# A change to a kernel

A Trainium2 kernel in Tile. Each change is traced through the code before it is run; then its result is given, and at the end why.

## The inputs

From the reference program:

~~~python
D_MODEL = 1024
BATCH = 1
SEQ = 512
DEPTH = 2
CHUNK = 64
N_MIXERS = 4
N_A = len(range(0, DEPTH, N_MIXERS))
N_B = len(range(1, DEPTH, N_MIXERS))
N_C = len(range(2, DEPTH, N_MIXERS))
N_D = len(range(3, DEPTH, N_MIXERS))
EPS = 1e-6
Q_BLOCK = 128
MLA_HEADS = 16
MLA_NOPE = 64
MLA_ROPE = 32
MLA_QK = MLA_NOPE + MLA_ROPE
MLA_V = 64
MLA_Q_RANK = 384
MLA_KV_RANK = 256
ROPE_BASE = 10000.0
ML_HEADS = 4
ML_QK = D_MODEL // 8
ML_V = D_MODEL // 4
GATE_CAP = 15.0
GLA_HEADS = 4
GLA_K = D_MODEL // 8
GLA_V = D_MODEL // 4
GLA_GATE_RANK = 16
GLA_TAU = 16.0
CONV_WIDTH = 31
D_FF = 4 * D_MODEL
kernel_name = 'hybrid_streaming_encoder_block'
~~~

The reference program's inputs, by name, type and shape:

~~~text
x: float32 [1, 512, 1024]
norm_mix: float32 [2, 1024]
norm_ffn: float32 [2, 1024]
mla_w_dq: float32 [1, 1024, 384]
mla_q_norm: float32 [1, 384]
mla_w_uq: float32 [1, 384, 1536]
mla_w_dkv: float32 [1, 1024, 288]
mla_kv_norm: float32 [1, 256]
mla_w_ukv: float32 [1, 256, 2048]
mla_q_gain: float32 [1, 96]
mla_k_gain: float32 [1, 96]
mla_w_o: float32 [1, 1024, 1024]
mlstm_w_in: float32 [1, 1024, 3072]
mlstm_w_if: float32 [1, 1024, 8]
mlstm_b_if: float32 [1, 8]
mlstm_head_norm: float32 [1, 1024]
mlstm_w_o: float32 [1, 1024, 1024]
gla_w_in: float32 [0, 1024, 3072]
gla_w_a1: float32 [0, 1024, 16]
gla_w_a2: float32 [0, 16, 512]
gla_b_a: float32 [0, 512]
gla_head_norm: float32 [0, 1024]
gla_w_o: float32 [0, 1024, 1024]
conv_w_pw1: float32 [0, 1024, 2048]
conv_b_pw1: float32 [0, 2048]
conv_w_dw: float32 [0, 31, 1024]
conv_b_dw: float32 [0, 1024]
conv_ln_g: float32 [0, 1024]
conv_ln_b: float32 [0, 1024]
conv_w_pw2: float32 [0, 1024, 1024]
conv_b_pw2: float32 [0, 1024]
ffn_w1: float32 [2, 1024, 4096]
ffn_w2: float32 [2, 4096, 1024]
~~~

## The kernel

This version passes the check below.

~~~python
import math
from contextlib import ExitStack
import numpy as np
import concourse.bass as bass
import concourse.tile as tile
from concourse import mybir
from concourse._compat import with_exitstack
F32 = mybir.dt.float32
F32R = mybir.dt.float32r
AF = mybir.ActivationFunctionType
ALU = mybir.AluOpType
AX = mybir.AxisListType
P = 128
T = 512
NB = T // P
D = 1024
KD = D // P
DFF = 4096
EPS = 1e-6
H = 16
NOPE = 64
ROPE = 32
QK = 96
VD = 64
QR = 384
KVR = 256
NP_ = H // 2
PAIR_W = 3 * 2 * QK + 2 * 2 * (NOPE + VD)
MH = 4
DK = 128
DV = 256
CAP = 15.0
WMAX = 1088
C_ID = 0
C_U = C_ID + P
C_L = C_U + P
C_MB = C_L + P
C_GQ = C_MB + P
C_GK = C_GQ + QK
C_BIF = C_GK + QK
C_NM = C_BIF + 2 * MH
C_NF = C_NM + 2 * KD
C_QN = C_NF + 2 * KD
C_KN = C_QN + 3
C_HN = C_KN + 2
C_END = C_HN + 8
@with_exitstack
def trunk(ctx: ExitStack, tc, a, yT, dbg=None):
    nc = tc.nc
    mult, add, sub, amax, amin, apow = ALU.mult, ALU.add, ALU.subtract, ALU.max, ALU.min, ALU.pow
    cp = ctx.enter_context(tc.tile_pool(name="cp", bufs=1))
    wp = ctx.enter_context(tc.tile_pool(name="wp", bufs=3))
    up = ctx.enter_context(tc.tile_pool(name="up", bufs=2))
    sp = ctx.enter_context(tc.tile_pool(name="sp", bufs=4))
    pp = ctx.enter_context(tc.tile_pool(name="pp", bufs=2, space=bass.MemoryType.PSUM))
    uid = [0]
    def nm(s):
        uid[0] += 1
        return f"{s}_{uid[0]}"
    def ps_mm():
        return pp.tile([P, 512], F32, tag="mm", bufs=3, name=nm("mm"))
    def ps_tp():
        return pp.tile([P, 512], F32, tag="tp", bufs=4, name=nm("tp"))
    def tmp(dt=F32):
        return up.tile([P, 512], dt, tag="t", bufs=8, name=nm("t"))
    def small(n=16):
        return sp.tile([P, 16], F32, tag="sm", bufs=24, name=nm("sm"))[:, :n]
    def big(dt):
        return up.tile([P, 4, 512], dt, tag="big", bufs=6, name=nm("big"))
    cst = cp.tile([P, C_END], F32, name="cst")
    def xtile():
        return up.tile([P, T], F32, tag="x", bufs=KD, name=nm("x"))
    def load_x():
        for m in range(KD):
            xs[m] = xtile()
            nc.sync.dma_start(xs[m], a["xT"][m])
    xs = {}
    nc.sync.dma_start(cst, a["const"])
    load_x()
    ident = cst[:, C_ID:C_ID + P]
    umask = cst[:, C_U:C_U + P]
    lmask = cst[:, C_L:C_L + P]
    mbig = cst[:, C_MB:C_MB + P]
    ones = cp.tile([P, P], F32, name="ones")
    nc.gpsimd.memset(ones, 1.0)
    nhalf = cp.tile([P, 16], F32, name="nhalf")
    nc.gpsimd.memset(nhalf, -0.5)
    phalf = cp.tile([P, 16], F32, name="phalf")
    nc.gpsimd.memset(phalf, 0.5)
    amask = cp.tile([P, T], F32, name="amask")
    nc.gpsimd.memset(amask, 0.0)
    nc.gpsimd.memset(amask[0:64, T - 64:T], -1e30)
    def load_w(src, n):
        raw = wp.tile([P, WMAX], F32, tag="wr", name=nm("wr"))
        nc.sync.dma_start(raw[:, :n], src)
        hi = wp.tile([P, WMAX], F32R, tag="wh", name=nm("wh"))
        lo = wp.tile([P, WMAX], F32R, tag="wl", name=nm("wl"))
        nc.scalar.copy(hi[:, :n], raw[:, :n])
        nc.vector.tensor_sub(lo[:, :n], raw[:, :n], hi[:, :n].bitcast(F32))
        return hi, lo
    def mm3(out, lh, ll, rh, rl, start, stop):
        nc.tensor.matmul(out, lhsT=lh, rhs=rh, start=start, stop=False)
        nc.tensor.matmul(out, lhsT=lh, rhs=rl, start=False, stop=False)
        nc.tensor.matmul(out, lhsT=ll, rhs=rh, start=False, stop=stop)
    def proj(out, w, off, stride, m, rhs):
        n = len(rhs)
        hi, lo = w
        for k in range(n):
            c = slice(off + k * stride, off + k * stride + m)
            mm3(out, hi[:, c], lo[:, c], rhs[k][0], rhs[k][1], k == 0, k == n - 1)
    def col_stat(sq, scale_ap, dim, with_root=False):
        ps = ps_tp()
        for t in range(NB):
            nc.tensor.matmul(ps[:, 2 * t:2 * t + 2], lhsT=sq[:, t * P:(t + 1) * P], rhs=ones[:, 0:2],
                             start=True, stop=True)
        return ps[:, 0:2 * NB].rearrange("p (t two) -> p t two", two=2)[:, :, 0]
    def rows(r):
        dg = tmp()
        for t in range(NB):
            nc.vector.tensor_scalar_mul(dg[:, t * P:(t + 1) * P], ident, r[:, t:t + 1])
        ps = ps_tp()
        nc.tensor.matmul(ps, lhsT=ones, rhs=dg, start=True, stop=True)
        return ps
    def xsplit(x, g, first, acc):
        hi = up.tile([P, T], F32R, tag="xg", bufs=2 * KD, name=nm("xgh"))
        lo = up.tile([P, T], F32R, tag="xg", bufs=2 * KD, name=nm("xgl"))
        nc.vector.tensor_scalar_mul(hi, x, g)
        nc.vector.scalar_tensor_tensor(lo, x, g, hi.bitcast(F32), op0=mult, op1=sub)
        if first:
            nc.scalar.activation(acc, x, AF.Square)
        else:
            sq = tmp()
            nc.scalar.activation(sq, x, AF.Square)
            nc.gpsimd.tensor_add(acc, acc, sq)
        return hi, lo
    def rms(acc, root=False):
        st = col_stat(acc, None, D)
        u = small(NB)
        nc.vector.tensor_scalar(u, st, 1.0 / D, EPS, op0=mult, op1=add)
        r = cp.tile([P, NB], F32, tag="rms", bufs=3, name=nm("r"))
        nc.gpsimd.tensor_tensor(r, u, nhalf[:, :NB], op=apow)
        if root:
            ri = cp.tile([P, NB], F32, tag="rms", bufs=3, name=nm("ri"))
            nc.gpsimd.tensor_tensor(ri, u, phalf[:, :NB], op=apow)
            return r, ri
        return r
    def rows_sb(r):
        ps = rows(r)
        R = up.tile([P, T], F32, tag="aR", bufs=1, name=nm("R"))
        nc.scalar.copy(R, ps)
        return R
    def prep(gcol):
        acc = up.tile([P, T], F32, tag="aR", bufs=1, name=nm("acc"))
        xg = [xsplit(xs[k], cst[:, gcol + k:gcol + k + 1], k == 0, acc) for k in range(KD)]
        return xg, acc
    def mla():
        xg, acc = prep(C_NM)
        A, B = big(F32R), big(F32R)
        Cq = [up.tile([P, T], F32R, tag="ck", bufs=2, name=nm("ck")) for _ in range(2)]
        cqh = [A[:, 0], A[:, 1], A[:, 2]]
        cql = [B[:, 0], B[:, 1], B[:, 2]]
        ckh = [A[:, 3], Cq[0]]
        ckl = [B[:, 3], Cq[1]]
        sqq = tmp()
        sqk = tmp()
        def zpiece(w, g, hi, lo, acc2, first):
            ps = ps_mm()
            proj(ps, w, 0, P, P, xg)
            nc.scalar.activation(hi, ps, AF.Copy, scale=g)
            nc.vector.scalar_tensor_tensor(lo, ps, g, hi.bitcast(F32), op0=mult, op1=sub)
            if first:
                nc.scalar.activation(acc2, ps, AF.Square)
            else:
                s2 = tmp()
                nc.scalar.activation(s2, ps, AF.Square)
                nc.gpsimd.tensor_add(acc2, acc2, s2)
        w = load_w(a["w_kr"], KD * ROPE)
        ps = ps_mm()
        proj(ps[0:ROPE], w, 0, ROPE, ROPE, xg)
        krT = tmp()
        nc.scalar.copy(krT[0:ROPE], ps[0:ROPE])
        for m in range(2):
            zpiece(load_w(a["w_dkv"][m], D), cst[:, C_KN + m:C_KN + m + 1], ckh[m], ckl[m], sqk, m == 0)
        rx = rms(acc)
        for m in range(3):
            zpiece(load_w(a["w_dq"][m], D), cst[:, C_QN + m:C_QN + m + 1], cqh[m], cql[m], sqq, m == 0)
        rx2 = small(NB)
        nc.vector.tensor_mul(rx2, rx, rx)
        def lat_scale(sq, dim):
            st = col_stat(sq, None, dim)
            u = small(NB)
            nc.vector.scalar_tensor_tensor(u, st, 1.0 / dim, rx2, op0=mult, op1=mult)
            u2 = small(NB)
            nc.vector.tensor_scalar(u2, u, EPS, 0.0, op0=add, op1=add)
            p_ = small(NB)
            nc.gpsimd.tensor_tensor(p_, u2, nhalf[:, :NB], op=apow)
            o = cp.tile([P, NB], F32, name=nm("ls"))
            nc.vector.tensor_mul(o, p_, rx)
            return o
        bsc = lat_scale(sqk, KVR)
        asc = lat_scale(sqq, QR)
        a2 = cp.tile([P, NB], F32, name="a2")
        nc.vector.scalar_tensor_tensor(a2, asc, 1.0 / QK, asc, op0=mult, op1=mult)
        b2 = cp.tile([P, NB], F32, name="b2")
        nc.vector.scalar_tensor_tensor(b2, bsc, 1.0 / QK, bsc, op0=mult, op1=mult)
        a1 = cp.tile([P, NB], F32, name="a1")
        nc.vector.tensor_scalar_mul(a1, asc, QK ** -0.5)
        gq = cst[:, C_GQ:C_GQ + QK]
        gk = cst[:, C_GK:C_GK + QK]
        gn = cp.tile([P, NOPE], F32, name="gn")
        nc.vector.tensor_mul(gn, gq[:, :NOPE], gk[:, :NOPE])
        krp = ps_tp()
        for t in range(NB):
            nc.tensor.transpose(krp[:, t * ROPE:(t + 1) * ROPE], krT[0:ROPE, t * P:(t + 1) * P], ident[0:ROPE, 0:ROPE])
        kr = cp.tile([P, NB, ROPE], F32, name="kr")
        nc.vector.tensor_copy(kr, krp[:, :NB * ROPE].rearrange("p (t r) -> p t r", t=NB))
        scr = tmp()
        rope = tmp()
        nc.sync.dma_start(rope[:, :2 * NB * ROPE], a["rope"])
        cosT = rope[:, :NB * ROPE].rearrange("p (b r) -> p b r", b=NB)
        sinT = rope[:, NB * ROPE:2 * NB * ROPE].rearrange("p (b r) -> p b r", b=NB)
        def sc4(n):
            return scr[:, n * NB * ROPE:(n + 1) * NB * ROPE].rearrange("p (t r) -> p t r", t=NB)
        krsq, kg, t1, t2 = (sc4(n) for n in range(4))
        nc.vector.tensor_mul(krsq, kr, kr)
        kss = small(NB)
        nc.vector.reduce_sum(kss, krsq, axis=AX.X)
        kre = cp.tile([P, NB], F32, name="kre")
        nc.vector.scalar_tensor_tensor(kre, kss, 1.0 / QK, rx2, op0=mult, op1=mult)
        nc.vector.tensor_scalar(kre, kre, EPS, 0.0, op0=add, op1=add)
        kk = cp.tile([P, NB, 2, ROPE], F32, name="kk")
        csg = cp.tile([P, NB, 2, ROPE], F32, name="csg")
        hf = ROPE // 2
        for t in range(NB):
            nc.gpsimd.tensor_mul(kg[:, t], kr[:, t], gk[:, NOPE:QK])
            nc.gpsimd.tensor_mul(csg[:, t, 0], cosT[:, t], gq[:, NOPE:QK])
            nc.gpsimd.tensor_mul(csg[:, t, 1], sinT[:, t], gq[:, NOPE:QK])
        nc.vector.tensor_scalar_mul(csg[:, :, 1, hf:], csg[:, :, 1, hf:], -1.0)
        nc.vector.tensor_mul(t1, kg, cosT)
        nc.vector.tensor_mul(t2, kg, sinT)
        nc.vector.tensor_sub(kk[:, :, 0, 0:hf], t1[:, :, 0:hf], t2[:, :, hf:])
        nc.vector.tensor_add(kk[:, :, 0, hf:], t1[:, :, hf:], t2[:, :, 0:hf])
        nc.vector.tensor_copy(kk[:, :, 1, 0:hf], kk[:, :, 0, hf:])
        nc.vector.tensor_copy(kk[:, :, 1, hf:], kk[:, :, 0, 0:hf])
        if dbg is not None and "kk" in dbg:
            nc.sync.dma_start(dbg["kk"], kk.rearrange("p a b c -> p (a b c)"))
        oT = []
        def vhead(v, t):
            return v[:, t, 0:2 * P].rearrange("p (h e) -> p h e", h=2)
        class Pair:
            pass
        def start_pair(g):
            S = Pair()
            S.f = {}
            S.p = [{}, {}]
            S.pT = [None, None]
            S.w = load_w(a["w_qkv"][g], PAIR_W)
            S.vth = up.tile([P, NB, DV + 2], F32R, tag="v", bufs=5, name=nm("vh"))
            S.vtl = up.tile([P, NB, DV + 2], F32R, tag="v", bufs=5, name=nm("vl"))
            for t in range(NB):
                nc.gpsimd.memset(vhead(S.vth.bitcast(F32), t)[:, :, VD:], 0.0)
                nc.gpsimd.memset(vhead(S.vtl.bitcast(F32), t)[:, :, VD:], 0.0)
            S.sq = sp.tile([P, 2, NB], F32, tag="scq", bufs=4, name=nm("scq"))
            return S
        def pair_tok(S, t):
            hi, lo = S.w
            ps = ps_mm()
            tk = slice(t * P, (t + 1) * P)
            NQ, NK = 2 * QK, 2 * (NOPE + VD)
            for k in range(3):
                c = slice(k * NQ, (k + 1) * NQ)
                mm3(ps[:, 0:NQ], cqh[k][:, tk], cql[k][:, tk], hi[:, c], lo[:, c], k == 0, k == 2)
            for k in range(2):
                c = slice(3 * NQ + k * NK, 3 * NQ + (k + 1) * NK)
                mm3(ps[:, NQ:NQ + NK], ckh[k][:, tk], ckl[k][:, tk], hi[:, c], lo[:, c], k == 0, k == 1)
            q = ps[:, 0:NQ].rearrange("p (h e) -> p h e", h=2)
            kv = ps[:, NQ:NQ + NK].rearrange("p (h e) -> p h e", h=2)
            kn, v = kv[:, :, 0:NOPE], kv[:, :, NOPE:]
            sq = tmp()
            sq_q = sq[:, 0:NQ].rearrange("p (h e) -> p h e", h=2)
            sq_k = sq[:, NQ:NQ + 2 * NOPE].rearrange("p (h e) -> p h e", h=2)
            nc.scalar.activation(sq_q, q, AF.Square)
            nc.scalar.activation(sq_k, kn, AF.Square)
            ss = small(4)
            nc.vector.reduce_sum(ss[:, 0:2], sq_q, axis=AX.X)
            nc.vector.reduce_sum(ss[:, 2:4], sq_k, axis=AX.X)
            u = small(4)
            nc.vector.tensor_scalar(u[:, 0:2], ss[:, 0:2], a2[:, t:t + 1], EPS, op0=mult, op1=add)
            nc.vector.tensor_scalar(u[:, 2:4], ss[:, 2:4], b2[:, t:t + 1], kre[:, t:t + 1], op0=mult, op1=add)
            r = small(4)
            nc.gpsimd.tensor_tensor(r, u, nhalf[:, 0:4], op=apow)
            nc.vector.tensor_scalar_mul(S.sq[:, :, t], r[:, 0:2], a1[:, t:t + 1])
            kb = small(2)
            nc.vector.tensor_scalar_mul(kb, r[:, 2:4], bsc[:, t:t + 1])
            kx = small(2)
            nc.vector.tensor_scalar_mul(kx, r[:, 2:4], rx[:, t:t + 1])
            f = up.tile([P, 4, P], F32, tag="t", bufs=8, name=nm("f"))
            nc.vector.tensor_mul(f[:, 0:2, 0:NOPE], q[:, :, 0:NOPE], gn.unsqueeze(1).broadcast_to([P, 2, NOPE]))
            for h in range(2):
                nc.vector.tensor_mul(f[:, h, NOPE:P].rearrange("p (c r) -> p c r", c=2),
                                     q[:, h, NOPE:QK].unsqueeze(1).broadcast_to([P, 2, ROPE]), csg[:, t])
                nc.vector.tensor_scalar_mul(f[:, 2 + h, 0:NOPE], kn[:, h], kb[:, h:h + 1])
                nc.gpsimd.tensor_scalar(f[:, 2 + h, NOPE:P], kk[:, t].rearrange("p c r -> p (c r)"),
                                        kx[:, h:h + 1], 0.0, op0=mult, op1=add)
            nc.scalar.activation(vhead(S.vth, t)[:, :, 0:VD], v, AF.Copy, scale=bsc[:, t:t + 1])
            nc.vector.scalar_tensor_tensor(vhead(S.vtl, t)[:, :, 0:VD], v, bsc[:, t:t + 1],
                                           vhead(S.vth.bitcast(F32), t)[:, :, 0:VD], op0=mult, op1=sub)
            S.f[t] = f
        def pair_qk(S, t):
            if t == 0:
                S.qkh, S.qkl = big(F32R), big(F32R)
            f = S.f.pop(t)
            tk = slice(t * P, (t + 1) * P)
            pt = ps_tp()
            for j in range(4):
                nc.tensor.transpose(pt[:, j * P:(j + 1) * P], f[:, j], ident)
            p4 = pt.rearrange("p (j e) -> p j e", j=4)
            nc.scalar.copy(S.qkh[:, :, tk], p4)
            nc.vector.tensor_sub(S.qkl[:, :, tk], p4, S.qkh.bitcast(F32)[:, :, tk])
        PT_OFF = [0, 512, 1024, 896]
        def score_mm(S, h, i):
            n = (i + 1) * P
            tk = slice(i * P, n)
            ps = ps_tp()
            mm3(ps[:, :n], S.qkh[:, h, tk], S.qkl[:, h, tk], S.qkh[:, 2 + h, :n], S.qkl[:, 2 + h, :n], True, True)
            if i == 0:
                S.mx = small(NB)
            S.p[h][i] = xtile()
            nc.vector.tensor_tensor_reduce(out=S.p[h][i][:, :n], in0=ps[:, :n], in1=amask[:, T - n:T], scale=1.0,
                                           scalar=-3e38, op0=add, op1=amax, accum_out=S.mx[:, i:i + 1])
        def softmax(S, h):
            sc = S.sq[:, h]
            nb, sm, rs = small(NB), small(NB), small(NB)
            nc.vector.scalar_tensor_tensor(nb, S.mx, -1.0, sc, op0=mult, op1=mult)
            for i in range(NB):
                p_ = S.p[h][i][:, :(i + 1) * P]
                nc.scalar.activation(p_, p_, AF.Exp, scale=sc[:, i:i + 1], bias=nb[:, i:i + 1],
                                     accum_out=sm[:, i:i + 1])
            nc.vector.reciprocal(rs, sm)
            for i in range(NB):
                p_ = S.p[h][i][:, :(i + 1) * P]
                nc.gpsimd.tensor_scalar(p_, p_, rs[:, i:i + 1], 0.0, op0=mult, op1=add)
        def p_bank(S, h, bank):
            if bank == 0:
                S.pT[h] = [up.tile([P, 1280], F32R, tag="pt", bufs=4, name=nm("pt")) for _ in range(2)]
            ph, pl = S.pT[h]
            pt = ps_tp()
            w_ = 0
            for j in ((0,), (1, 3), (2,))[bank]:
                for i in range(j, NB):
                    nc.tensor.transpose(pt[:, w_:w_ + P], S.p[h][i][:, j * P:(j + 1) * P], ident)
                    w_ += P
            c = slice(bank * 512, bank * 512 + w_)
            nc.scalar.copy(ph[:, c], pt[:, :w_])
            nc.vector.tensor_sub(pl[:, c], pt[:, :w_], ph[:, c].bitcast(F32))
        def pv(S, h, j):
            if h == 0 and j == 0:
                S.po = pp.tile([P, 512], F32, tag="po", bufs=1, name=nm("po"))
            ph, pl = S.pT[h]
            c = slice(64 * h, 64 * h + P)
            n = T - j * P
            o = PT_OFF[j]
            mm3(S.po[:, j * P:], S.vth[:, j, c], S.vtl[:, j, c], ph[:, o:o + n], pl[:, o:o + n],
                h == 0 and j == 0, h == 1 and j == NB - 1)
            if h == 1 and j == NB - 1:
                oh = up.tile([P, T], F32R, tag="xg", bufs=2 * KD, name=nm("oh"))
                ol = up.tile([P, T], F32R, tag="xg", bufs=2 * KD, name=nm("ol"))
                nc.scalar.copy(oh, S.po)
                nc.vector.tensor_sub(ol, S.po, oh.bitcast(F32))
                oT.append((oh, ol))
        ORDER = "T0 P0 S0 S1 T1 S2 S3 T2 X0 P1 V0 V1 X1 V2 V3".split()
        pairs = [start_pair(0)]
        for t in range(NB):
            pair_tok(pairs[0], t)
        pairs.append(start_pair(1))
        for t in range(NB):
            pair_qk(pairs[0], t)
        for t in range(2):
            pair_tok(pairs[1], t)
        for n in range(H + 1):
            for o in ORDER:
                c = int(o[1])
                if o[0] == "S" and n < H:
                    score_mm(pairs[n // 2], n % 2, c)
                    if c == NB - 1:
                        softmax(pairs[n // 2], n % 2)
                elif o[0] == "T" and n:
                    p_bank(pairs[(n - 1) // 2], (n - 1) % 2, c)
                elif o[0] == "V" and n:
                    pv(pairs[(n - 1) // 2], (n - 1) % 2, c)
                elif o[0] == "P":
                    g, t = (n + 3) // 2, 2 * ((n + 1) % 2) + c
                    if g < NP_:
                        if t == 0:
                            pairs.append(start_pair(g))
                        pair_tok(pairs[g], t)
                elif o[0] == "X":
                    g, t = (n + 2) // 2, 2 * (n % 2) + c
                    if g < NP_:
                        pair_qk(pairs[g], t)
        load_x()
        out_proj(a["w_oa"], oT)
    def out_proj(wsrc, rhs):
        for m in range(KD):
            ps = ps_mm()
            proj(ps, load_w(wsrc[m], D), 0, P, P, rhs)
            nc.vector.tensor_add(xs[m], xs[m], ps)
    def ffn(layer, last):
        xg, acc = prep(C_NF + layer * KD)
        R = rows_sb(rms(acc))
        for q in range(4):
            hh = [big(F32R) for _ in range(2)]
            hl = [big(F32R) for _ in range(2)]
            hs = []
            for m in range(8):
                ps = ps_mm()
                proj(ps, load_w(a["w1"][layer, q * 8 + m], D), 0, P, P, xg)
                z = tmp()
                nc.vector.scalar_tensor_tensor(z, ps, 0.0, R, op0=amax, op1=mult)
                nc.scalar.activation(z, z, AF.Square)
                h_, l_ = hh[m // 4][:, m % 4], hl[m // 4][:, m % 4]
                nc.gpsimd.tensor_scalar(h_, z, 1.0, 0.0, op0=mult, op1=add)
                nc.vector.tensor_sub(l_, z, h_.bitcast(F32))
                hs.append((h_, l_))
            for m in range(KD):
                ps = ps_mm()
                proj(ps, load_w(a["w2"][layer, q, m], D), 0, P, P, hs)
                nc.vector.tensor_add(xs[m], xs[m], ps)
                if last and q == 3:
                    nc.sync.dma_start(yT[m], xs[m])
    def mlstm():
        xg, acc = prep(C_NM + KD)
        r, ri = rms(acc, root=True)
        R = rows_sb(r)
        out_h = [big(F32R) for _ in range(2)]
        out_l = [big(F32R) for _ in range(2)]
        G = {}
        def gates(gps):
            g = cp.tile([P, NB, 2 * MH], F32, name="gates")
            for t in range(NB):
                nc.vector.scalar_tensor_tensor(g[:, t], gps[t], r[:, t:t + 1], cst[:, C_BIF:C_BIF + 2 * MH],
                                               op0=mult, op1=add)
            nc.scalar.activation(g, g, AF.Tanh, scale=1.0 / CAP)
            e = cp.tile([P, NB, MH], F32, name="g_e")
            nc.scalar.activation(e, g[:, :, MH:], AF.Exp, scale=-CAP)
            u = cp.tile([P, NB, MH], F32, name="g_u")
            nc.vector.tensor_scalar_add(u, e, 1.0)
            l_ = cp.tile([P, NB, MH], F32, name="g_l")
            nc.scalar.activation(l_, u, AF.Ln)
            d = cp.tile([P, NB, MH], F32, name="g_d")
            nc.vector.tensor_scalar_add(d, u, -1.0)
            nc.vector.reciprocal(d, d)
            nc.vector.tensor_mul(d, d, e)
            lf = cp.tile([P, NB, MH], F32, name="g_lf")
            nc.vector.scalar_tensor_tensor(lf, l_, -1.0, d, op0=mult, op1=mult)
            G["lf"] = lf
            lff = lf.rearrange("p t h -> p (t h)")
            ps = ps_tp()
            nc.tensor.matmul(ps[:, 0:16], lhsT=lmask, rhs=lff, start=True, stop=True)
            nc.tensor.matmul(ps[:, 16:32], lhsT=ones, rhs=lff, start=True, stop=True)
            st = cp.tile([P, 2, NB, MH], F32, name="g_st")
            nc.vector.tensor_copy(st.rearrange("p a t h -> p (a t h)"), ps[:, 0:32])
            suf, tot = st[:, 0], st[:, 1]
            li = g[:, :, 0:MH]
            bd = cp.tile([P, NB, MH], F32, name="g_bd")
            nc.vector.tensor_sub(bd, suf, tot)
            nc.vector.scalar_tensor_tensor(bd, li, CAP, bd, op0=mult, op1=add)
            G["bd"] = bd
            cr = cp.tile([P, NB, NB, MH], F32, name="g_cr")
            for j in range(NB - 1):
                nc.vector.scalar_tensor_tensor(cr[:, j, j + 1], li[:, j], CAP, suf[:, j], op0=mult, op1=add)
                for i in range(j + 2, NB):
                    nc.vector.tensor_add(cr[:, j, i], cr[:, j, i - 1], tot[:, i - 1])
                nc.scalar.activation(cr[:, j, j + 1:], cr[:, j, j + 1:], AF.Exp)
                nc.vector.tensor_scalar(cr[:, j, j + 1:], cr[:, j, j + 1:], r[:, j:j + 1], DK ** -0.5,
                                        op0=mult, op1=mult)
            G["cr"] = cr
            cs = cp.tile([P, NB], F32, name="g_cs")
            nc.vector.tensor_scalar_mul(cs, r, DK ** -0.5)
            G["cs"] = cs
        for h in range(MH):
            nv = DV + (2 * MH if h == 0 else 0)
            src = a["w_v0"] if h == 0 else a["w_v"][h - 1]
            ws = [load_w(src[c], 4 * nv) for c in range(2)]
            vh = up.tile([P, NB, DV + 2], F32R, tag="v", bufs=5, name=nm("mvh"))
            vl = up.tile([P, NB, DV + 2], F32R, tag="v", bufs=5, name=nm("mvl"))
            nc.gpsimd.memset(vh.bitcast(F32)[:, :, DV:], 1.0)
            nc.gpsimd.memset(vl.bitcast(F32)[:, :, DV:], 0.0)
            gps = []
            for t in range(NB):
                tk = slice(t * P, (t + 1) * P)
                ps = ps_mm()
                for k in range(KD):
                    hi, lo = ws[k // 4]
                    c = slice((k % 4) * nv, (k % 4 + 1) * nv)
                    mm3(ps[:, :nv], xg[k][0][:, tk], xg[k][1][:, tk], hi[:, c], lo[:, c], k == 0, k == KD - 1)
                nc.scalar.activation(vh[:, t, 0:DV], ps[:, 0:DV], AF.Copy, scale=r[:, t:t + 1])
                nc.vector.scalar_tensor_tensor(vl[:, t, 0:DV], ps[:, 0:DV], r[:, t:t + 1],
                                               vh.bitcast(F32)[:, t, 0:DV], op0=mult, op1=sub)
                if h == 0:
                    gs = small(2 * MH)
                    nc.vector.tensor_copy(gs, ps[:, DV:nv])
                    gps.append(gs)
            if h == 0:
                gates(gps)
            qk = big(F32R)
            for n, wsrc in enumerate((a["w_mq"][h], a["w_mk"][h])):
                ps = ps_mm()
                proj(ps, load_w(wsrc, D), 0, P, P, xg)
                nc.scalar.copy(qk[:, 2 * n], ps)
                nc.vector.tensor_sub(qk[:, 2 * n + 1], ps, qk.bitcast(F32)[:, 2 * n])
            qh, ql, kh, kl = (qk[:, n] for n in range(4))
            ul = tmp()
            for i in range(NB):
                nc.vector.tensor_scalar_mul(ul[:, i * P:(i + 1) * P], umask, G["lf"][:, i, h:h + 1])
            bc = ps_tp()
            nc.tensor.matmul(bc, lhsT=ones, rhs=ul, start=True, stop=True)
            E = tmp()
            nc.scalar.activation(E, bc, AF.Exp)
            dd = tmp()
            for i in range(NB):
                c = slice(i * P, (i + 1) * P)
                nc.vector.scalar_tensor_tensor(dd[:, c], bc[:, c], G["bd"][:, i, h:h + 1], mbig, op0=add, op1=amin)
            nc.scalar.activation(dd, dd, AF.Exp)
            off = [0, 512, 896, 1152]
            ah = up.tile([P, 1280], F32R, tag="pt", bufs=4, name=nm("ah"))
            al = up.tile([P, 1280], F32R, tag="pt", bufs=4, name=nm("al"))
            for j in range(NB):
                n = T - j * P
                ps = ps_tp()
                af = tmp()
                ks = slice(j * P, (j + 1) * P)
                mm3(ps[:, :n], kh[:, ks], kl[:, ks], qh[:, j * P:], ql[:, j * P:], True, True)
                for i in range(j, NB):
                    c = slice((i - j) * P, (i - j + 1) * P)
                    pc = ps[:, (i - j) * P:(i - j + 1) * P]
                    if i == j:
                        nc.vector.scalar_tensor_tensor(af[:, c], pc, G["cs"][:, j:j + 1], dd[:, ks], op0=mult, op1=mult)
                    else:
                        nc.vector.scalar_tensor_tensor(af[:, c], pc, G["cr"][:, j, i, h:h + 1],
                                                       E[:, i * P:(i + 1) * P], op0=mult, op1=mult)
                c = slice(off[j], off[j] + n)
                nc.gpsimd.tensor_scalar(ah[:, c], af[:, :n], 1.0, 0.0, op0=mult, op1=add)
                nc.vector.tensor_sub(al[:, c], af[:, :n], ah[:, c].bitcast(F32))
            sg = []
            for n in range(2):
                ps = ps_mm()
                proj(ps, load_w(a["w_mo"][2 * h + n], D), 0, P, P, xg)
                t_ = tmp()
                nc.vector.tensor_mul(t_, ps, R)
                nc.scalar.activation(t_, t_, AF.Tanh, scale=0.5)
                sg.append(t_)
            hb = [tmp(), tmp()]
            ss = small(NB)
            dn = small(NB)
            for i in range(NB):
                ps = ps_tp()
                for j in range(i + 1):
                    c = slice(off[j] + (i - j) * P, off[j] + (i - j + 1) * P)
                    mm3(ps[:, :DV + 2], ah[:, c], al[:, c], vh[:, j], vl[:, j], j == 0, j == i)
                hv = hb[i // 2][:, (i % 2) * DV:(i % 2 + 1) * DV]
                nc.scalar.copy(hv, ps[:, 0:DV])
                sq = tmp()
                nc.scalar.activation(sq[:, :DV], ps[:, 0:DV], AF.Square, accum_out=ss[:, i:i + 1])
                nc.vector.tensor_copy(dn[:, i:i + 1], ps[:, DV:DV + 1])
            nd = small(NB)
            nc.vector.tensor_scalar_mul(nd, dn, -1.0)
            nc.vector.tensor_tensor(dn, dn, nd, op=amax)
            nc.vector.tensor_tensor(dn, dn, ri, op=amax)
            nc.vector.scalar_tensor_tensor(nd, dn, EPS, dn, op0=mult, op1=mult)
            u = small(NB)
            nc.vector.scalar_tensor_tensor(u, ss, 1.0 / DV, nd, op0=mult, op1=add)
            hr = small(NB)
            nc.gpsimd.tensor_tensor(hr, u, nhalf[:, :NB], op=apow)
            for i in range(NB):
                hv = hb[i // 2][:, (i % 2) * DV:(i % 2 + 1) * DV]
                nc.vector.tensor_scalar_mul(hv, hv, hr[:, i:i + 1])
            gh = small(2)
            nc.vector.tensor_scalar_mul(gh, cst[:, C_HN + 2 * h:C_HN + 2 * h + 2], 0.5)
            for n in range(2):
                ps = ps_tp()
                for i in range(NB):
                    o = (i % 2) * DV + n * P
                    nc.tensor.transpose(ps[:, i * P:(i + 1) * P], hb[i // 2][:, o:o + P], ident)
                t_ = sg[n]
                nc.vector.scalar_tensor_tensor(t_, t_, 1.0, ps, op0=add, op1=mult)
                m = 2 * h + n
                oh, ol = out_h[m // 4][:, m % 4], out_l[m // 4][:, m % 4]
                nc.scalar.activation(oh, t_, AF.Copy, scale=gh[:, n:n + 1])
                nc.vector.scalar_tensor_tensor(ol, t_, gh[:, n:n + 1], oh.bitcast(F32), op0=mult, op1=sub)
        out_proj(a["w_ob"], [(out_h[m // 4][:, m % 4], out_l[m // 4][:, m % 4]) for m in range(KD)])
    mla()
    ffn(0, False)
    mlstm()
    ffn(1, True)
def _tables():
    c = np.zeros((P, C_END), np.float32)
    c[:, C_ID:C_ID + P] = np.eye(P)
    i = np.arange(P)
    c[:, C_U:C_U + P] = i[:, None] <= i[None, :]
    c[:, C_L:C_L + P] = i[:, None] > i[None, :]
    c[:, C_MB:C_MB + P] = np.where(i[:, None] <= i[None, :], 16.0, -1e30)
    half = ROPE // 2
    inv = (np.float32(10000.0) ** (-np.arange(half, dtype=np.float32) / np.float32(half))).astype(np.float32)
    ang = np.arange(T, dtype=np.float32)[:, None] * inv[None, :]
    rope = []
    for f in (np.cos, np.sin):
        v = f(ang.astype(np.float64)).astype(np.float32)
        rope.append(np.concatenate([v, v], axis=1).reshape(NB, P, ROPE).transpose(1, 0, 2).reshape(P, -1))
    return c, np.concatenate(rope, axis=1)
def _layout(i):
    def f(n):
        return np.asarray(i[n], dtype=np.float32)
    def tiles(w):
        k, m = w.shape
        return w.reshape(k // P, P, m // P, P).transpose(2, 1, 0, 3).reshape(m // P, P, k)
    def cols(w):
        k, m = w.shape
        return w.reshape(k // P, P, m).transpose(1, 0, 2).reshape(P, -1)
    o = {}
    o["xT"] = f("x")[0].T.reshape(KD, P, T)
    c, o["rope"] = _tables()
    c[:, C_GQ:C_GQ + QK] = f("mla_q_gain")[0]
    c[:, C_GK:C_GK + QK] = f("mla_k_gain")[0]
    c[:, C_BIF:C_BIF + 2 * MH] = f("mlstm_b_if")[0]
    c[:, C_NM:C_NM + 2 * KD] = f("norm_mix").reshape(2 * KD, P).T
    c[:, C_NF:C_NF + 2 * KD] = f("norm_ffn").reshape(2 * KD, P).T
    c[:, C_QN:C_QN + 3] = f("mla_q_norm").reshape(3, P).T
    c[:, C_KN:C_KN + 2] = f("mla_kv_norm").reshape(2, P).T
    c[:, C_HN:C_HN + 8] = f("mlstm_head_norm").reshape(8, P).T
    o["const"] = c
    o["w_dq"] = tiles(f("mla_w_dq")[0])
    dkv = f("mla_w_dkv")[0]
    o["w_dkv"] = tiles(dkv[:, :KVR])
    o["w_kr"] = cols(dkv[:, KVR:])
    uq = f("mla_w_uq")[0].reshape(3, P, NP_, 2 * QK).transpose(2, 1, 0, 3).reshape(NP_, P, -1)
    ukv = f("mla_w_ukv")[0].reshape(2, P, NP_, 2 * (NOPE + VD)).transpose(2, 1, 0, 3).reshape(NP_, P, -1)
    o["w_qkv"] = np.concatenate([uq, ukv], axis=2)
    o["w_oa"] = tiles(f("mla_w_o")[0])
    w_in = f("mlstm_w_in")[0]
    hq, hv = MH * DK, MH * DV
    o["w_mq"] = tiles(w_in[:, :hq])
    o["w_mk"] = tiles(w_in[:, hq:2 * hq])
    wv = w_in[:, 2 * hq:2 * hq + hv]
    v0 = np.concatenate([wv[:, :DV], f("mlstm_w_if")[0]], axis=1)
    o["w_v0"] = np.stack([cols(v0[:D // 2]), cols(v0[D // 2:])])
    o["w_v"] = np.stack([np.stack([cols(wv[:D // 2, h * DV:(h + 1) * DV]), cols(wv[D // 2:, h * DV:(h + 1) * DV])])
                         for h in range(1, MH)])
    o["w_mo"] = tiles(w_in[:, 2 * hq + hv:])
    o["w_ob"] = tiles(f("mlstm_w_o")[0])
    o["w1"] = np.stack([tiles(w) for w in f("ffn_w1")])
    o["w2"] = np.stack([np.stack([tiles(w[q * D:(q + 1) * D]) for q in range(4)]) for w in f("ffn_w2")])
    return {k: np.ascontiguousarray(v) for k, v in o.items()}
def kernel(**inputs):
    import concourse.bacc as bacc
    from concourse.bass_utils import run_bass_kernel_spmd
    nc = bacc.Bacc("TRN2", target_bir_lowering=False, num_devices=1)
    host = _layout(inputs)
    arrays = {f"in_{k}": v for k, v in host.items()}
    aps = {k: nc.dram_tensor(f"in_{k}", v.shape, mybir.dt.from_np(v.dtype), kind="ExternalInput").ap()
           for k, v in host.items()}
    out = nc.dram_tensor("out_yT", (KD, P, T), F32, kind="ExternalOutput").ap()
    with tile.TileContext(nc) as tc:
        trunk(tc, aps, out)
    res = run_bass_kernel_spmd(nc, [arrays], core_ids=[0])
    yT = res.results[0]["out_yT"]
    return np.ascontiguousarray(yT.reshape(D, T).T).reshape(1, T, D)
~~~

## The check

Each version is built for the chip and then run in the instruction-level simulator with its race detector on. The run must end, and the outputs must be finite and agree with the reference within bounds. A version can fail by a data race, a semaphore race, a deadlock, NaN or inf, wrong values, a read of memory that it has not written, or a refusal by the build. The simulator fills memory that was never written with NaN and refuses most reads of bytes that still belong to an earlier tile. Tile gives a tile its slot at its first write; tiles of one tag take their slots in the order in which the code first writes them, while other ready work may be reordered; a deadlock over slots is found when the kernel is built.

## Change 1, to the kernel above

~~~diff
--- before.py
+++ after.py
@@ -53,6 +53,13 @@
     up = ctx.enter_context(tc.tile_pool(name="up", bufs=2))
     sp = ctx.enter_context(tc.tile_pool(name="sp", bufs=4))
     pp = ctx.enter_context(tc.tile_pool(name="pp", bufs=2, space=bass.MemoryType.PSUM))
+    class InOrder:
+        def __init__(self, eng):
+            self.eng = eng
+        def __getattr__(self, op):
+            f = getattr(self.eng, op)
+            return lambda *args, **kw: tc.keep_in_program_order(f(*args, **kw))
+    pe = InOrder(nc.tensor)
     uid = [0]
     def nm(s):
         uid[0] += 1
@@ -67,6 +74,18 @@
         return sp.tile([P, 16], F32, tag="sm", bufs=24, name=nm("sm"))[:, :n]
     def big(dt):
         return up.tile([P, 4, 512], dt, tag="big", bufs=6, name=nm("big"))
+    class Tri:
+        BANK, OFF = (0, 1, 2, 1), (0, 0, 0, 384)
+        def __init__(self):
+            self.t = [None] * 3
+        def bank(self, b):
+            if self.t[b] is None:
+                n = (512, 512, 256)[b]
+                self.t[b] = up.tile([P, n], F32R, tag=f"tri{n}", bufs=6 if n == 512 else 3, name=nm("tri"))
+            return self.t[b]
+        def at(self, j, a=0, b=None):
+            b = T - j * P if b is None else b
+            return self.bank(self.BANK[j])[:, self.OFF[j] + a:self.OFF[j] + b]
     cst = cp.tile([P, C_END], F32, name="cst")
     def xtile():
         return up.tile([P, T], F32, tag="x", bufs=KD, name=nm("x"))
@@ -99,9 +118,9 @@
         nc.vector.tensor_sub(lo[:, :n], raw[:, :n], hi[:, :n].bitcast(F32))
         return hi, lo
     def mm3(out, lh, ll, rh, rl, start, stop):
-        nc.tensor.matmul(out, lhsT=lh, rhs=rh, start=start, stop=False)
-        nc.tensor.matmul(out, lhsT=lh, rhs=rl, start=False, stop=False)
-        nc.tensor.matmul(out, lhsT=ll, rhs=rh, start=False, stop=stop)
+        pe.matmul(out, lhsT=lh, rhs=rh, start=start, stop=False)
+        pe.matmul(out, lhsT=lh, rhs=rl, start=False, stop=False)
+        pe.matmul(out, lhsT=ll, rhs=rh, start=False, stop=stop)
     def proj(out, w, off, stride, m, rhs):
         n = len(rhs)
         hi, lo = w
@@ -111,7 +130,7 @@
     def col_stat(sq, scale_ap, dim, with_root=False):
         ps = ps_tp()
         for t in range(NB):
-            nc.tensor.matmul(ps[:, 2 * t:2 * t + 2], lhsT=sq[:, t * P:(t + 1) * P], rhs=ones[:, 0:2],
+            pe.matmul(ps[:, 2 * t:2 * t + 2], lhsT=sq[:, t * P:(t + 1) * P], rhs=ones[:, 0:2],
                              start=True, stop=True)
         return ps[:, 0:2 * NB].rearrange("p (t two) -> p t two", two=2)[:, :, 0]
     def rows(r):
@@ -119,7 +138,7 @@
         for t in range(NB):
             nc.vector.tensor_scalar_mul(dg[:, t * P:(t + 1) * P], ident, r[:, t:t + 1])
         ps = ps_tp()
-        nc.tensor.matmul(ps, lhsT=ones, rhs=dg, start=True, stop=True)
+        pe.matmul(ps, lhsT=ones, rhs=dg, start=True, stop=True)
         return ps
     def xsplit(x, g, first, acc):
         hi = up.tile([P, T], F32R, tag="xg", bufs=2 * KD, name=nm("xgh"))
@@ -211,7 +230,7 @@
         nc.vector.tensor_mul(gn, gq[:, :NOPE], gk[:, :NOPE])
         krp = ps_tp()
         for t in range(NB):
-            nc.tensor.transpose(krp[:, t * ROPE:(t + 1) * ROPE], krT[0:ROPE, t * P:(t + 1) * P], ident[0:ROPE, 0:ROPE])
+            pe.transpose(krp[:, t * ROPE:(t + 1) * ROPE], krT[0:ROPE, t * P:(t + 1) * P], ident[0:ROPE, 0:ROPE])
         kr = cp.tile([P, NB, ROPE], F32, name="kr")
         nc.vector.tensor_copy(kr, krp[:, :NB * ROPE].rearrange("p (t r) -> p t r", t=NB))
         scr = tmp()
@@ -255,8 +274,8 @@
             S.p = [{}, {}]
             S.pT = [None, None]
             S.w = load_w(a["w_qkv"][g], PAIR_W)
-            S.vth = up.tile([P, NB, DV + 2], F32R, tag="v", bufs=5, name=nm("vh"))
-            S.vtl = up.tile([P, NB, DV + 2], F32R, tag="v", bufs=5, name=nm("vl"))
+            S.vth = up.tile([P, NB, DV + 2], F32R, tag="v", bufs=6, name=nm("vh"))
+            S.vtl = up.tile([P, NB, DV + 2], F32R, tag="v", bufs=6, name=nm("vl"))
             for t in range(NB):
                 nc.gpsimd.memset(vhead(S.vth.bitcast(F32), t)[:, :, VD:], 0.0)
                 nc.gpsimd.memset(vhead(S.vtl.bitcast(F32), t)[:, :, VD:], 0.0)
@@ -313,11 +332,10 @@
             tk = slice(t * P, (t + 1) * P)
             pt = ps_tp()
             for j in range(4):
-                nc.tensor.transpose(pt[:, j * P:(j + 1) * P], f[:, j], ident)
+                pe.transpose(pt[:, j * P:(j + 1) * P], f[:, j], ident)
             p4 = pt.rearrange("p (j e) -> p j e", j=4)
             nc.scalar.copy(S.qkh[:, :, tk], p4)
             nc.vector.tensor_sub(S.qkl[:, :, tk], p4, S.qkh.bitcast(F32)[:, :, tk])
-        PT_OFF = [0, 512, 1024, 896]
         def score_mm(S, h, i):
             n = (i + 1) * P
             tk = slice(i * P, n)
@@ -342,25 +360,22 @@
                 nc.gpsimd.tensor_scalar(p_, p_, rs[:, i:i + 1], 0.0, op0=mult, op1=add)
         def p_bank(S, h, bank):
             if bank == 0:
-                S.pT[h] = [up.tile([P, 1280], F32R, tag="pt", bufs=4, name=nm("pt")) for _ in range(2)]
-            ph, pl = S.pT[h]
+                S.pT[h] = (Tri(), Tri())
+            ph, pl = (x.bank(bank) for x in S.pT[h])
             pt = ps_tp()
             w_ = 0
             for j in ((0,), (1, 3), (2,))[bank]:
                 for i in range(j, NB):
-                    nc.tensor.transpose(pt[:, w_:w_ + P], S.p[h][i][:, j * P:(j + 1) * P], ident)
+                    pe.transpose(pt[:, w_:w_ + P], S.p[h][i][:, j * P:(j + 1) * P], ident)
                     w_ += P
-            c = slice(bank * 512, bank * 512 + w_)
-            nc.scalar.copy(ph[:, c], pt[:, :w_])
-            nc.vector.tensor_sub(pl[:, c], pt[:, :w_], ph[:, c].bitcast(F32))
+            nc.scalar.copy(ph, pt[:, :w_])
+            nc.vector.tensor_sub(pl, pt[:, :w_], ph.bitcast(F32))
         def pv(S, h, j):
             if h == 0 and j == 0:
                 S.po = pp.tile([P, 512], F32, tag="po", bufs=1, name=nm("po"))
             ph, pl = S.pT[h]
             c = slice(64 * h, 64 * h + P)
-            n = T - j * P
-            o = PT_OFF[j]
-            mm3(S.po[:, j * P:], S.vth[:, j, c], S.vtl[:, j, c], ph[:, o:o + n], pl[:, o:o + n],
+            mm3(S.po[:, j * P:], S.vth[:, j, c], S.vtl[:, j, c], ph.at(j), pl.at(j),
                 h == 0 and j == 0, h == 1 and j == NB - 1)
             if h == 1 and j == NB - 1:
                 oh = up.tile([P, T], F32R, tag="xg", bufs=2 * KD, name=nm("oh"))
@@ -456,8 +471,8 @@
             G["lf"] = lf
             lff = lf.rearrange("p t h -> p (t h)")
             ps = ps_tp()
-            nc.tensor.matmul(ps[:, 0:16], lhsT=lmask, rhs=lff, start=True, stop=True)
-            nc.tensor.matmul(ps[:, 16:32], lhsT=ones, rhs=lff, start=True, stop=True)
+            pe.matmul(ps[:, 0:16], lhsT=lmask, rhs=lff, start=True, stop=True)
+            pe.matmul(ps[:, 16:32], lhsT=ones, rhs=lff, start=True, stop=True)
             st = cp.tile([P, 2, NB, MH], F32, name="g_st")
             nc.vector.tensor_copy(st.rearrange("p a t h -> p (a t h)"), ps[:, 0:32])
             suf, tot = st[:, 0], st[:, 1]
@@ -482,8 +497,8 @@
             nv = DV + (2 * MH if h == 0 else 0)
             src = a["w_v0"] if h == 0 else a["w_v"][h - 1]
             ws = [load_w(src[c], 4 * nv) for c in range(2)]
-            vh = up.tile([P, NB, DV + 2], F32R, tag="v", bufs=5, name=nm("mvh"))
-            vl = up.tile([P, NB, DV + 2], F32R, tag="v", bufs=5, name=nm("mvl"))
+            vh = up.tile([P, NB, DV + 2], F32R, tag="v", bufs=6, name=nm("mvh"))
+            vl = up.tile([P, NB, DV + 2], F32R, tag="v", bufs=6, name=nm("mvl"))
             nc.gpsimd.memset(vh.bitcast(F32)[:, :, DV:], 1.0)
             nc.gpsimd.memset(vl.bitcast(F32)[:, :, DV:], 0.0)
             gps = []
@@ -514,7 +529,7 @@
             for i in range(NB):
                 nc.vector.tensor_scalar_mul(ul[:, i * P:(i + 1) * P], umask, G["lf"][:, i, h:h + 1])
             bc = ps_tp()
-            nc.tensor.matmul(bc, lhsT=ones, rhs=ul, start=True, stop=True)
+            pe.matmul(bc, lhsT=ones, rhs=ul, start=True, stop=True)
             E = tmp()
             nc.scalar.activation(E, bc, AF.Exp)
             dd = tmp()
@@ -522,9 +537,7 @@
                 c = slice(i * P, (i + 1) * P)
                 nc.vector.scalar_tensor_tensor(dd[:, c], bc[:, c], G["bd"][:, i, h:h + 1], mbig, op0=add, op1=amin)
             nc.scalar.activation(dd, dd, AF.Exp)
-            off = [0, 512, 896, 1152]
-            ah = up.tile([P, 1280], F32R, tag="pt", bufs=4, name=nm("ah"))
-            al = up.tile([P, 1280], F32R, tag="pt", bufs=4, name=nm("al"))
+            ah, al = Tri(), Tri()
             for j in range(NB):
                 n = T - j * P
                 ps = ps_tp()
@@ -539,9 +552,8 @@
                     else:
                         nc.vector.scalar_tensor_tensor(af[:, c], pc, G["cr"][:, j, i, h:h + 1],
                                                        E[:, i * P:(i + 1) * P], op0=mult, op1=mult)
-                c = slice(off[j], off[j] + n)
-                nc.gpsimd.tensor_scalar(ah[:, c], af[:, :n], 1.0, 0.0, op0=mult, op1=add)
-                nc.vector.tensor_sub(al[:, c], af[:, :n], ah[:, c].bitcast(F32))
+                nc.gpsimd.tensor_scalar(ah.at(j), af[:, :n], 1.0, 0.0, op0=mult, op1=add)
+                nc.vector.tensor_sub(al.at(j), af[:, :n], ah.at(j).bitcast(F32))
             sg = []
             for n in range(2):
                 ps = ps_mm()
@@ -556,8 +568,8 @@
             for i in range(NB):
                 ps = ps_tp()
                 for j in range(i + 1):
-                    c = slice(off[j] + (i - j) * P, off[j] + (i - j + 1) * P)
-                    mm3(ps[:, :DV + 2], ah[:, c], al[:, c], vh[:, j], vl[:, j], j == 0, j == i)
+                    c = ((i - j) * P, (i - j + 1) * P)
+                    mm3(ps[:, :DV + 2], ah.at(j, *c), al.at(j, *c), vh[:, j], vl[:, j], j == 0, j == i)
                 hv = hb[i // 2][:, (i % 2) * DV:(i % 2 + 1) * DV]
                 nc.scalar.copy(hv, ps[:, 0:DV])
                 sq = tmp()
@@ -581,7 +593,7 @@
                 ps = ps_tp()
                 for i in range(NB):
                     o = (i % 2) * DV + n * P
-                    nc.tensor.transpose(ps[:, i * P:(i + 1) * P], hb[i // 2][:, o:o + P], ident)
+                    pe.transpose(ps[:, i * P:(i + 1) * P], hb[i // 2][:, o:o + P], ident)
                 t_ = sg[n]
                 nc.vector.scalar_tensor_tensor(t_, t_, 1.0, ps, op0=add, op1=mult)
                 m = 2 * h + n
~~~

### Trace

1. Hunks in order.
 - `InOrder`/`pe`: wraps `nc.tensor`; each result goes through `tc.keep_in_program_order`.
 - `Tri`: up to three tiles, tags `tri512` (bufs 6) and `tri256` (bufs 3), with `BANK` and `OFF` tables.
 - `mm3`, `col_stat`, `rows`, `krp`, `pair_qk`, `gates`, `bc` and the final mLSTM transposes: same operands, now via `pe`.
 - `start_pair` and mLSTM `vh`/`vl`: tag `v` goes from 5 to 6 bufs.
 - `PT_OFF` and tag `pt` go away; `p_bank`, `pv` and mLSTM `ah`/`al` use `Tri`.

2. Names. `pe` is bound before any helper runs. `self.eng` is set in `__init__`, so `__getattr__` fires only for op names such as `matmul`. `Tri` methods see `up`, `nm`, `T`, `P` as closure names and reach `BANK`, `OFF` through `self`. The body of `tc.keep_in_program_order` is not printed; the name is taken as keeping these instructions in code order.

3. Space, per partition, with small tiles rounded to 32 B.
 - `cp`: `cst` 757*4 = 3028, rounded 3040; ones 512; nhalf and phalf 128; amask 2048; rms 96; two ls 64; a2, b2, a1 96; gn 256; kr 512; kre 32; kk and csg 2048; gates 128; five g_ tiles 320; g_st 128; g_bd 64; g_cr 256; g_cs 32. Sum 9760.
 - `wp`: 9*4352 = 39168. `sp`: 1536+128 = 1664.
 - `up` before: t 16384, big 49152, x 16384, xg 32768, aR 2048, ck 4096, v 5*4128 = 20640, pt 4*5120 = 20480; 161952.
 - Total before 212544, against about 208 KiB.
 - After: v +4128; pt becomes 6*2048 + 3*1024 = 15360, which is -5120. Total 211552, about 1,300 B under. The Trainium skill gives about 208 KiB usable on trn2 after the DMA scratch, so this fits.

4. Layout of `Tri` in MLA. Old offsets were 0, 512, 1024, 896. New: j=0 in bank 0 at 0, width 512; j=1 in bank 1 at 0, width 384; j=3 in bank 1 at 384, width 128; j=2 in bank 2 at 0, width 256. `p_bank` writes `((0,), (1, 3), (2,))[bank]`: bank 0 gives 4 blocks, `w_` = 512; bank 1 gives 3+1, 512; bank 2 gives 2, 256. So `nc.scalar.copy(ph, pt[:, :w_])` has equal shapes in all three cases, and every byte of each tile is written. `pv` reads `ph.at(j)`: for j=3 it is 384:512, exactly the (3,3) block. Matching moving widths are `S.po[:, j*P:]` = 512, 384, 256, 128.

5. Does the mLSTM leave a hole? Trip j=0 writes `ah.at(0)` 0:512; j=1 bank 1 0:384; j=2 bank 2 0:256; j=3 bank 1 384:512. `al.at(j)` likewise on VectorE. Reads: `c = ((i-j)*P, (i-j+1)*P)`; i=0, j=0 gives 0:128; i=2, j=1 gives bank 1 128:256; i=3, j=2 gives bank 2 128:256; i=3, j=3 gives `at(3, 0, 128)` = 384:512. The old offsets 0, 512, 896, 1152 held the same blocks. All reads fall inside written bytes, and the read loop follows the whole write loop.

6. Slots of `tri512`/`tri256`. One head takes hi0, lo0, hi1, lo1 (512) and hi2, lo2 (256). The next head's hi0, lo0 take slots five and six; its hi1, lo1 wait for the earlier head's hi0, lo0. Their last reader is `V0`, in trip n; the waiting `T1` is in trip n+1 and `ORDER` ends with `V3`. So the release precedes the wait in code. `tri256`: the new lo2 waits for the old hi2, released by `V2` of the trip before. In mLSTM, head 1's `ah` bank 1 waits for head 0's numerator matmuls, which are also earlier. At the MLA/mLSTM border all readers are earlier than `ffn(0)`.

7. The fixed PE order can turn a reorder that used to save the kernel into a cycle. Is there a tag whose wait is met only by later code? Tag `v`: `start_pair(2)` runs at n=1, `P0`: g = 4//2 = 2, t=0. Pairs 0 and 1 still hold four slots, since pair 0's `V3` for h=1 comes at n=2. With 5 bufs, vl2 would wait for code after it; with 6, it has a slot. At n=3, pair 3 takes pair 0's slots, whose last `pv` ran at n=2. Last: n=13 starts g=8, not below `NP_`; pair 7 starts at n=11, pair 4 having ended at n=10.

8. Same question for the other tags, in code order.
 - `big`: A, B, plus two pairs' qkh/qkl = 6. Pair 2 asks at n=2, `X0`; pair 0's last score is `S3` at n=1. ffn: four per q, and the next q's wait is on earlier `w2` matmuls. mLSTM: four out tiles plus `qk`, with up to one spare.
 - `x`: eight loads read by `prep`, then four `S.p` per head. At `S3` of trip n both heads hold 8; trip n+1's `S0` follows `T2` of trip n. Final `load_x` comes after the last transpose.
 - `t`: at most four live `f` plus one `sq`; in mLSTM E, dd, two sg, two hb and a passing tile stay at or below 8.
 - `xg`: 16 oh/ol for 8 pairs, after the projections; later preps follow `out_proj`, the last `w1` or the last `w_mo`.
 - `po`: written at n=1, freed by the copies at n=2 `V3`, reused at n=3.
 - `mm`, `tp`: each tile's consumers are coded right after its matmuls; `bc` is read by E and dd before the score loop can cycle four slots.
 - Weights: at most two sets are live beside a passing one; `scq` at most three of four; `aR` acc is read by `col_stat` before R is written.
 Each wait points backward in code, so the oldest unissued instruction can always go.

9. PSUM accumulation. Banks are 3+4+1 = 8, unchanged. The Trainium skill says a start clears the written-bits over a bank and quadrants, so two open groups in one bank and the same quadrants, each with its own start, would break. `pair_tok` finishes the q group before the kv start; `S.po` has one start, `h == 0 and j == 0`, over all 512 columns, and the later narrower matmuls add. The fixed order preserves this sequence.

10. Engines and hazards. GpSimd writes only SBUF `ah.at(j)` from SBUF `af`; PSUM is read by ScalarE and VectorE only. F32R outputs are still produced by the same copy/subtract pairs. Splitting one tile into three leaves Tile tracking each separately, and the views never cross a tile. No wait written by hand was removed.

11. Weighing: no fault was found. The riskiest new access is PE order meeting the slot waits of tag `v` at n=1; `bufs=6` closes it. The riskiest new read is `at(3)` in the shared bank 1, closed by `OFF` 384 and the (1, 3) write. The remaining doubt is the unseen ordering call. The forecast is a pass.

Verdict before the run: it passes the check (chance of passing: 88 in 100).

### Result

The version passed the check.

## Why change 1 passed

A near version deadlocked:

~~~text
DeadlockException: Deadlock detected!
Tile vl_190_919 (needed by I-921, InstMemset from kernel.py::269) is waiting for a slot of tag 'v' of pool 'up' (bufs=5); all of that tag's slots are held by vh_126_640, vh_189_918, vh_88_455, vl_127_641, vl_89_456.
Tile wh_430_2000 (needed by I-2002, InstTensorCopy from kernel.py::105) is waiting for a slot of tag 'wh' of pool 'wp' (bufs=3); all of that tag's slots are held by wh_187_914, wh_268_1276, wh_349_1638.
Tile wr_742_3362 (needed by I-3363, InstDMACopy from kernel.py::102) is waiting for a slot of tag 'wr' of pool 'wp' (bufs=3); all of that tag's slots are held by wr_429_1998, wr_510_2360, wr_591_2722.
[cut]
~~~

From that version to this one (the hunks that bear on the fault; 5 others are left out):

~~~diff
--- before.py
+++ after.py
@@ -75,4 +75,16 @@
     def big(dt):
         return up.tile([P, 4, 512], dt, tag="big", bufs=6, name=nm("big"))
+    class Tri:
+        BANK, OFF = (0, 1, 2, 1), (0, 0, 0, 384)
+        def __init__(self):
+            self.t = [None] * 3
+        def bank(self, b):
+            if self.t[b] is None:
+                n = (512, 512, 256)[b]
+                self.t[b] = up.tile([P, n], F32R, tag=f"tri{n}", bufs=6 if n == 512 else 3, name=nm("tri"))
+            return self.t[b]
+        def at(self, j, a=0, b=None):
+            b = T - j * P if b is None else b
+            return self.bank(self.BANK[j])[:, self.OFF[j] + a:self.OFF[j] + b]
     cst = cp.tile([P, C_END], F32, name="cst")
     def xtile():
@@ -263,6 +275,6 @@
             S.pT = [None, None]
             S.w = load_w(a["w_qkv"][g], PAIR_W)
-            S.vth = up.tile([P, NB, DV + 2], F32R, tag="v", bufs=5, name=nm("vh"))
-            S.vtl = up.tile([P, NB, DV + 2], F32R, tag="v", bufs=5, name=nm("vl"))
+            S.vth = up.tile([P, NB, DV + 2], F32R, tag="v", bufs=6, name=nm("vh"))
+            S.vtl = up.tile([P, NB, DV + 2], F32R, tag="v", bufs=6, name=nm("vl"))
             for t in range(NB):
                 nc.gpsimd.memset(vhead(S.vth.bitcast(F32), t)[:, :, VD:], 0.0)
@@ -350,6 +361,6 @@
         def p_bank(S, h, bank):
             if bank == 0:
-                S.pT[h] = [up.tile([P, 1280], F32R, tag="pt", bufs=4, name=nm("pt")) for _ in range(2)]
-            ph, pl = S.pT[h]
+                S.pT[h] = (Tri(), Tri())
+            ph, pl = (x.bank(bank) for x in S.pT[h])
             pt = ps_tp()
             w_ = 0
@@ -366,7 +376,5 @@
             ph, pl = S.pT[h]
             c = slice(64 * h, 64 * h + P)
-            n = T - j * P
-            o = PT_OFF[j]
-            mm3(S.po[:, j * P:], S.vth[:, j, c], S.vtl[:, j, c], ph[:, o:o + n], pl[:, o:o + n],
+            mm3(S.po[:, j * P:], S.vth[:, j, c], S.vtl[:, j, c], ph.at(j), pl.at(j),
                 h == 0 and j == 0, h == 1 and j == NB - 1)
             if h == 1 and j == NB - 1:
@@ -490,6 +498,6 @@
             src = a["w_v0"] if h == 0 else a["w_v"][h - 1]
             ws = [load_w(src[c], 4 * nv) for c in range(2)]
-            vh = up.tile([P, NB, DV + 2], F32R, tag="v", bufs=5, name=nm("mvh"))
-            vl = up.tile([P, NB, DV + 2], F32R, tag="v", bufs=5, name=nm("mvl"))
+            vh = up.tile([P, NB, DV + 2], F32R, tag="v", bufs=6, name=nm("mvh"))
+            vl = up.tile([P, NB, DV + 2], F32R, tag="v", bufs=6, name=nm("mvl"))
             nc.gpsimd.memset(vh.bitcast(F32)[:, :, DV:], 1.0)
             nc.gpsimd.memset(vl.bitcast(F32)[:, :, DV:], 0.0)
~~~

The place most likely to break is tag `v` once every PE instruction is kept in program order. At n=1, `P0` runs `start_pair(2)` while pairs 0 and 1 hold four slots. Pair 0's tiles are released only by its h=1 `pv` steps, coded at n=2. With `bufs=6` the third pair gets both slots at once.

The near version kept `bufs=5`. Its message names `vl_190_919` waiting in an `InstMemset`, with the slots held by `vh_88`, `vl_89`, `vh_126`, `vl_127` and `vh_189`: two full pairs and half of a third.

The link back to PE is likely tag `mm` (the message is cut). `pair_tok` reads `ps` into `S.vtl`, so each of pair 2's `ps` tiles stays held. Tokens 0 and 1 (n=1) and token 2 (n=2, `P0`) fill `bufs=3`. Token 3, at `P1`, stops PE just before `V0` to `V3`, which would free pair 0. The rule comes from the message and the code: a slot must not wait on an instruction that PE order places later than one that itself waits, directly or not, for that slot. The version before the change also had `bufs=5`, but its PE work was free to be reordered.

`Tri` pays for the sixth buffer: 4128 B more, 5120 B less, total 211552 B against about 208 KiB.

On a chip. No chip run of this version is shown, and a pass in the simulator leaves that open.

The trace in hindsight. The forecast was right. No step that the forecast rests on proved false. Two details are off without changing the outcome: step 2 calls `T` and `P` closure names, but they are module globals, and step 8 counts eight held `x` slots at `S3`, though `T0` and `T1` have by then coded the last reads of two of the earlier head's tiles. Step 7 decided it: pair 2 asks for its slots at n=1 while pair 0's last `pv` comes at n=2, and `bufs=6` covers that; the near version's five holders match its count. It did not show how a blocked memset would stop PE, which likely runs through tag `mm`, but its backward-wait argument for the passing version does not need that link. Step 8 left tag `sm` out of its list. Step 2 rested on the unprinted body of `tc.keep_in_program_order`; the near version's deadlock supports that reading, and the pass shows that the space of step 3 fits and that the slot rotation of `tri512` and `tri256` in step 6 holds, in the build and simulator only.

To carry over. When instructions of one engine are pinned to program order, check for each pool tag whether a tile's first write can wait on a release coded later on that engine, counting slots at the trip where a new tile set starts before the oldest ends, and check that any added buffer fits.
